# A change to a kernel

A Trainium2 kernel in raw Bass. Each change is traced through the code before it is run; then its result is given, and at the end why.

## The inputs

From the reference program:

~~~python
D_MODEL = 2048
BATCH = 1
SEQ = 256
DEPTH = 2
HEAD_DIM = 128
A_HEADS = 6
A_HALF = HEAD_DIM // 2
A_WIDTH = A_HEADS * HEAD_DIM
B_HEADS = 6
B_WIDTH = B_HEADS * HEAD_DIM
B_Q_RANK = 512
B_KV_RANK = 256
IDX_HEADS = 16
IDX_DIM = 64
TOPK_MAX = 256
C_GROUPS = 4
C_GROUP_DIM = 128
C_WIDTH = C_GROUPS * C_GROUP_DIM
CHUNK = 128
MIX_WIDTH = A_WIDTH + B_WIDTH + C_WIDTH
IN_SIZES = (A_WIDTH, A_WIDTH, A_WIDTH, B_Q_RANK, B_KV_RANK, IDX_DIM, IDX_HEADS, C_WIDTH, C_WIDTH)
IN_COLS = sum(IN_SIZES)
MEM_LEN = 256
X_HEADS = 4
X_DIM = 128
FFN_HIDDEN = ((-(-8 * D_MODEL // 3) + 255) // 256) * 256
REL_BUCKETS = 32
REL_MAX_DIST = 128
REL_HEADS = A_HEADS + B_HEADS
Q_BLOCK = 128
EPS = 1e-6
DEPTH_2 = 1
HEAD_DIM_2 = 64
N_Q_HEADS = D_MODEL // 128
N_KV_HEADS = 4
Q_PER_KV = N_Q_HEADS // N_KV_HEADS
ATTN_W = N_Q_HEADS * HEAD_DIM_2
KV_W = N_KV_HEADS * HEAD_DIM_2
WINDOW = 128
BLOCK = 128
SSM_W = D_MODEL // 2
GROUP = 16
N_GROUPS = SSM_W // GROUP
STATE = 64
NORM_EPS = 1e-6
def setup_inputs(seed=0):
    out = dict(first_inputs(seed))
    for name, value in second_inputs(seed + 1).items():
        if name != "x":
            out[name + "_2"] = value
    return out
def setup_inputs(seed=0):
    import zlib
    import numpy as np
    out = dict(_drawn_inputs(seed))
    spreads = {}
    factors = {'c_ln_g': 2.932,
     'c_ln_b': 6.368,
     'norm_w_2': 8.0,
     'q_norm_w_2': 8.0,
     'k_norm_w_2': 8.0,
     'sinks_2': 8.0,
     'A_re_2': 64.0,
     'A_im_2': 64.0,
     'log_dt_2': 64.0,
     'B_re_2': 64.0,
     'B_im_2': 64.0,
     'C_re_2': 64.0,
     'C_im_2': 64.0,
     'b_glu_2': 53.093}
    for name, (base, spread) in spreads.items():
        noise = np.random.default_rng([zlib.crc32(name.encode()), seed]).standard_normal(out[name].shape)
        drawn = base * np.exp(spread * noise) if base else spread * noise
        out[name] = __import__('jax').numpy.asarray(drawn.astype(out[name].dtype))
    for name, factor in factors.items():
        out[name] = (out[name] * factor).astype(out[name].dtype)
    return out
~~~

## The kernel

This version passes the check below. Parts that the changes do not touch are left out, as marked.

~~~python
import math
from contextlib import ExitStack
import concourse.bass as bass
import numpy as np
from concourse import mybir
F32 = mybir.dt.float32
F32R = mybir.dt.float32r
ALU = mybir.AluOpType
ACT = mybir.ActivationFunctionType
AX = mybir.AxisListType
P = 128
D = 2048
KD = D // P
T = 256
NT = T // P
L = 2
HA, HB, HX = 6, 6, 4
# ... lines 18 to 23 left out
KU = 2
W = 512
SLOTS = 4
WSLOT = KU * W
PACKED = ("va1",)
class Group:
# ... lines 30 to 36 stand in the diff
        self.blocks = width // P
def plan(specs):
    groups, unit = {}, 0
    for n, (name, kchunks, width, form) in enumerate(specs):
        groups[name] = Group(name, kchunks, width, form, unit, n)
        unit += groups[name].units
# ... lines 43 to 54 stand in the diff
LAYER += [("gate0", KD, W, "T"), ("up0", KD, W, "T")]
for _j in range(1, NJ):
    LAYER += [(f"gate{_j}", KD, W, "T"), (f"up{_j}", KD, W, "T")]
    LAYER += [(f"down{_j - 1}_{n}", 4, W, "T") for n in range(4)]
# ... lines 59 to 65 stand in the diff
    SECOND += [(f"ga{_n}", KD, W, "T"), (f"ap{_n}", 8, W, "T")]
SECOND += [("z0", KD, W, "C"), ("z1", KD, W, "C")]
SECOND += [(f"gs{_n}", KD, W, "T") for _n in range(4)]
for _n in range(2):
# ... lines 70 to 75 stand in the diff
def numbered(names):
    assert len(names) % 2 == 0, len(names)
    return {n: i for i, n in enumerate(names)}
def woven(groups, steps):
    units = [("unit", g, n) for g in groups for n in range(g.units)]
# ... lines 81 to 87 left out
MIX_ORDER = (2, 0, 1, 3)
def mixing_steps():
    ends, at = {}, 0
# ... lines 91 to 97 stand in the diff
    steps += [(at + 0.75 * n, "ix", n // 4, n % 4) for n in range(8)]
    steps += [(at + 6 + 0.75 * n, "top", 0, n, n + 1) for n in range(TOPK // 8)]
    steps += [(at + 12 + 1.2 * n, "top", 1, n, n + 1) for n in range(TOPK // 8)]
    for tag, at, pitch, late in (("b", ends["uk1"] + 2, 2.7, (1, 2, 3, 4)),
# ... lines 102 to 104 left out
        if tag == "a":
            spaced = [(p + (name in ("aT", "aV") and k == 5), n, name, k) for p, n, name, k in spaced]
            spaced = [(max(p, ends["va1"] + 1.6) if name == "aV" else p, n, name, k) for p, n, name, k in spaced]
        steps += [(p, name, k) for p, _, name, k in sorted(spaced, key=lambda e: (e[0], e[3], e[1]))]
# ... lines 109 to 117 stand in the diff
    if step in ("aL", "aT", "aV", "bL", "bT", "bV"):
        return [f"{step}{at[0]}"]
    if step in ("wL", "wT", "wV"):
# ... lines 121 to 137 left out
NCT = 8
def second_steps():
    steps = [(1, "head_rows"), (5, "head_turns")]
# ... lines 141 to 147 stand in the diff
        at += SG[name].units
        ends[name] = at
    steps = [(ends[name] + (3 if name == "ag0" else 1), "out", name) for name in names[:-1]] + \
        sorted(steps, key=lambda step: (step[0], step[-1] if len(step) == 3 else -1))
    for n, (name, at) in enumerate((("ag0", 4.5), ("ag1", 2.5))):
        steps += [(ends[name] + at, "silu", name), (ends[name] + at + 1.5, "ag_mul", n),
                  (ends[name] + at + 2.7, "ag_high", n), (ends[name] + at + 3.9, "ag_low", n)]
# ... lines 155 to 161 stand in the diff
        scan = [(0, "inputs", c, "re"), (1, "inputs", c, "im"), (11.9, "outputs", c), (12.9, "skip", c)]
        scan += [(0.6 + 0.6 * n, "back", c, n) for n in range(6)]
# ... lines 164 to 186 left out
    def __init__(self, layer, turn=None):
        self.layer, self.turn = layer, turn
    def n(self, kind, count):
        per, step, before = COUNTS[kind] if isinstance(kind, str) else (kind, 0, 0)
        if self.layer is None:
            return count
        value = self.layer * per + (before + count)
        return value if self.turn is None or not step else self.turn * step + value
# ... lines 195 to 213 left out
def build(nc, stream, x, mem, x_cols, mem_cols, params, rows, post_g, sparams, sinks, onehot, rel, b_rows, c_pack, out,
          toep_scratch, mem_scratch, turn_scratch, map_scratch, b_scratch, u_scratch):
    ctx = ExitStack()
    with ctx:
        place = [nc.sbuf_base + (-nc.sbuf_base) % 512]
        base = place[0]
        ctx.enter_context(nc.sbuf_tensor("arena", [P, (nc.sbuf_usable_end - base) // 4 - 16], F32))
        def at_offset(name, offset, shape, dt=F32):
            return nc.alloc_sbuf_tensor_at(name, shape, dt, offset=offset)
        def sb(name, shape, dt=F32):
            here = place[0]
            place[0] += (int(np.prod(shape[1:])) * 4 + 63) // 64 * 64
            assert place[0] <= nc.sbuf_usable_end - 64, (name, place[0])
            return at_offset(name, here, shape, dt)
        raw = [sb(f"raw{s}", [P, KU, W]) for s in range(SLOTS)]
        hi = [sb(f"hi{s}", [P, KU, W], F32R) for s in range(SLOTS)]
        lo = [sb(f"lo{s}", [P, KU, W], F32R) for s in range(SLOTS)]
        h = sb("h", [P, NT, D])
# ... lines 232 to 237 stand in the diff
        par_at = place[0]
        par = sb("par", [P, NPC])
# ... lines 240 to 250 left out
        lg = [at_offset(f"lg{n}", gpost_at + n * 4096, [P, 4, T]) for n in range(2)]
# ... lines 252 to 258 left out
        QA = sb("QA", [P, HA, T])
# ... lines 260 to 262 left out
        kaT = sb("kaT", [P, HA, T])
# ... lines 264 to 267 left out
        ckv = sb("ckv", [P, NT, 336])
# ... lines 269 to 284 left out
        rsb = sb("rsb", [P, T])
# ... lines 286 to 306 left out
        rsb2 = at_offset("rsb2", par_at, [P, T])
        rs_wide2 = at_offset("rs_wide2", par_at + 1024, [P, NT, P])
        m_at = row_at
        uT = at_offset("uT", m_at, [P, NCT, T])
# ... lines 311 to 347 left out
        acc = [ctx.enter_context(nc.psum_tensor(f"acc{n}", [P, NT, W], F32)) for n in range(2)]
        tp = [ctx.enter_context(nc.psum_tensor(f"tp{n}", [P, 4, T], F32)) for n in range(2)]
        accC = [a[:, :, :].rearrange("p a (b t) -> p (a b) t", t=T) for a in acc]
        def sem(name):
            return ctx.enter_context(nc.semaphore(name))
        raw_loaded = [sem(f"raw_loaded{s}") for s in range(SLOTS)]
# ... lines 354 to 359 stand in the diff
        tp_read = [sem(f"tp_read{n}") for n in range(2)]
# ... lines 361 to 401 left out
        cu_scaled = sem("cu_scaled")
        cu_ready = sem("cu_ready")
# ... lines 404 to 420 left out
        gated_c = sem("gated_c")
# ... lines 422 to 451 left out
        u_scaled = sem("u_scaled")
# ... lines 453 to 456 left out
        whole = sem("whole")
# ... lines 458 to 494 left out
        def flat(tensor):
# ... lines 496 to 502 stand in the diff
            return NARROW.get(u, W) if pos.layer in range(L) else W
# ... lines 504 to 510 left out
            return tp[turn % 2]
        def after_turn(eng, pos, turn):
# ... lines 513 to 519 stand in the diff
        SCALE_A, SCALE_B = 64 ** -0.5, P ** -0.5
        TWO_PI_HI = 6.28125
# ... lines 522 to 569 left out
                sp.dma_start(out[t * P:(t + 1) * P, 3 * W:4 * W], h[:, t, 3 * W:4 * W]).then_inc(out_stored, 16)
            sp.wait_ge(out_stored, 80)
# ... lines 572 to 578 stand in the diff
                        if also_read is not None:
                            also_read()
# ... lines 581 to 585 left out
                    pe.wait_ge(split_done, pos.n("unit", g.unit + n + 1 + SLOTS))
                    for k in range(g.ku):
                        c = n * g.ku + k
                        first, final = c == 0, c == g.kchunks - 1
                        high, low = part_of(hi[s], g, k), part_of(lo[s], g, k)
                        if g.form == "T":
                            for t in range(NT):
                                o = a[:, t, 0:g.width]
                                ah, al = a_h[:, c, t * P:(t + 1) * P], a_l[:, c, t * P:(t + 1) * P]
# ... lines 595 to 600 stand in the diff
                                wh, wl = hi[s][:, k, b * P:(b + 1) * P], lo[s][:, k, b * P:(b + 1) * P]
                                nc.tensor.matmul(o, wh, a_h[:, c, :], start=first and b % 2 == 0, stop=False,
                                                 skip_group_check=True)
                                nc.tensor.matmul(o, wh, a_l[:, c, :], start=False, stop=False, skip_group_check=True)
                                last = nc.tensor.matmul(o, wl, a_h[:, c, :], start=False, stop=final,
                                                        skip_group_check=True)
                    last.then_inc(unit_used, 1)
            def first_unit(pos, g, a_h, a_l):
                s = g.unit % SLOTS
                pe.wait_ge(acc_read[g.parity], pos.n("acc", g.turn + 1))
                pe.wait_ge(hi_done, g.unit + 1)
                for c in range(g.ku):
                    for b in range(g.blocks):
                        o, wh = accC[g.parity][:, b, :], hi[s][:, c, b * P:(b + 1) * P]
                        nc.tensor.matmul(o, wh, a_h[:, c, :], start=c == 0 and b % 2 == 0, stop=False,
                                         skip_group_check=True)
                        nc.tensor.matmul(o, wh, a_l[:, c, :], start=False, stop=False, skip_group_check=True)
                pe.wait_ge(split_done, g.unit + 1 + SLOTS)
# ... lines 619 to 622 left out
                last.then_inc(unit_used, 1)
            def last_product(pos, g, a_h, a_l, also_read=None):
                early = g.units - 2
# ... lines 626 to 628 left out
                for t in range(NT):
                    for n in range(early, g.units):
                        if n == 0 and t == 0:
                            pe.wait_ge(acc_read[g.parity], pos.n("acc", g.turn + 1))
# ... lines 633 to 635 left out
                        if t == 0:
                            pe.wait_ge(split_done, pos.n("unit", g.unit + n + 1 + SLOTS))
# ... lines 638 to 644 left out
                        if t == NT - 1:
                            last.then_inc(unit_used, 1)
# ... lines 647 to 654 left out
            def norm(pos, k, tag, turns):
                def part(q, ts):
# ... lines 657 to 672 left out
            def raw_norm(pos, k, tag, turns, g):
# ... lines 674 to 687 left out
                pe.wait_ge(acc_read[g.parity], pos.n("acc", g.turn + 1))
# ... lines 689 to 724 left out
            pe.sem_inc(unit_used, SLOTS)
            pe.wait_ge(const_ready, 1)
            pos = Pos(None)
            def mem_ready(n):
                pe.wait_ge(mem_half, n + 1)
                if n == 2:
                    pe.wait_ge(start_loaded, 32)
                    pe.wait_ge(acc_read[1], 1)
# ... lines 733 to 747 left out
            for n in range(MG["mem_k1"].units):
                product(pos, MG["mem_k1"], xh, xl, only=n, quad_ready=lambda q: pe.wait_ge(mem_split, q + 1))
            product(pos, MG["mem_v1"], xh, xl)
            for layer in range(L):
                pos = Pos(layer)
                ready = raw_norm(pos, 0, "pre", LTP, LG["cq"]) if layer else given_rows(pos)
                for step, *at in MIX:
# ... lines 755 to 800 left out
                    elif step == "aL":
# ... lines 802 to 808 stand in the diff
                                half = slice(64 * m, 64 * m + 64)
# ... lines 810 to 861 left out
                branch_products(pos, 0, "wo", xh, xl, lambda q: pe.wait_ge(mix_split, pos.n(4, q + 1)))
# ... lines 863 to 865 left out
                pe.wait_ge(acc_read[free.parity], pos.n("acc", free.turn + 1))
# ... lines 867 to 877 left out
                values = acc[LG["xq"].parity]
# ... lines 879 to 936 left out
            for step, *at in SMIX:
# ... lines 938 to 983 left out
                elif step == "inputs":
                    c, part = at
# ... lines 986 to 1029 left out
            def ahead(self, pos, g, limit=LU + SLOTS):
                while self.next < min(g.end + self.LEAD, limit):
                    self.split(pos, self.next)
                    self.next += 1
            def before(self, pos, g, n, limit):
                while self.next < min(g.unit + n + 1 + self.LEAD, limit):
                    self.split(pos, self.next)
                    self.next += 1
# ... lines 1038 to 1040 left out
        def _(act):
            def split(pos, u):
                s = u % SLOTS
                act.wait_ge(raw_loaded[s], pos.n("raw", 16 * (u // SLOTS + 1)))
                act.wait_ge(unit_used, pos.n("unit", u + 1))
# ... lines 1046 to 1048 left out
            def copy_group(pos, g, out, func=ACT.Copy):
# ... lines 1050 to 1052 left out
                nc.scalar.activation(out, a, func).then_inc(acc_read[g.parity], 1)
            def scaled_group(pos, g, out, func=ACT.Copy):
                units.ahead(pos, g)
                a = see_group(act, pos, g)
# ... lines 1057 to 1062 stand in the diff
                    if branch is not None:
                        hold(act, h_quads, pos.n(24, 8 * branch + 7 + t), passed)
# ... lines 1065 to 1138 left out
            for q in range(4):
                if q:
                    units.before(pos, MG["mem_k0"], (-3, -2, -1, 1)[q], MU)
                if q == 3:
                    act.wait_ge(toep_full, 1)
                    nc.scalar.activation(toep[:, :], acc[1][0:12, 0, 0:TOEP], ACT.Copy).then_inc(toep_copied, 1)
# ... lines 1145 to 1173 left out
            for q in range(4):
# ... lines 1175 to 1177 left out
                act.wait_ge(unit_used, g.unit + 2 * q + 2 + SLOTS)
# ... lines 1179 to 1181 left out
            def mem_values(l):
# ... lines 1183 to 1189 left out
                last.then_inc(acc_read[g.parity], 1)
# ... lines 1191 to 1209 left out
            for q in range(4):
                g = MG["mem_v1"]
                units.before(pos, g, 2 * q + 1, MU + SLOTS)
                act.wait_ge(unit_used, g.unit + 2 * q + 2 + SLOTS)
# ... lines 1214 to 1224 left out
            for layer in range(L):
# ... lines 1226 to 1234 left out
                for step, *at in MIX:
                    if step == "unit":
                        units.before(pos, *at, LU + SLOTS)
                    elif step == "out":
                        name = at[0]
                        out, func = {
# ... lines 1241 to 1245 left out
                            "va0": (va[:, :, 0:W], ACT.Copy), "va1": (va[:, :, W:HA * P], ACT.Copy),
                            "cv": (cv[:, :, :], ACT.Gelu_apprx_tanh),
# ... lines 1248 to 1262 stand in the diff
                            copy_group(pos, LG[name], out, func)
# ... lines 1264 to 1321 left out
                    elif step == "mix":
                        n = at[0]
                        s = MIX_ORDER.index(n)
                        if n == 3:
                            units.before(pos, LG["wo0"], 2, LU + SLOTS)
# ... lines 1327 to 1333 stand in the diff
                raw_norm(pos, 1, "xpre", LTP, lambda c: pcol("x_pre_g", c), LG["xq"])
# ... lines 1335 to 1364 left out
                def gate(pos, j):
# ... lines 1366 to 1374 left out
                    last.then_inc(acc_read[g.parity], 1)
# ... lines 1376 to 1399 left out
                else:
                    act.dma_start(craw[:, :, :, :].rearrange("p m s w -> p (m s w)"), c_pack).then_inc(craw_loaded, 16)
                    for j in range(1, NJ):
# ... lines 1403 to 1408 left out
                        if makes:
# ... lines 1410 to 1419 left out
                            last.then_inc(whole, 1)
# ... lines 1421 to 1461 left out
            def ahead(name):
                units.ahead(pos, SG[name], SU)
            def read_out(name, out, func=ACT.Copy):
# ... lines 1465 to 1467 left out
                nc.scalar.activation(out, a[:, :, :], func).then_inc(acc_read[g.parity], 1)
            def scaled_out(name, out, func=ACT.Copy):
# ... lines 1470 to 1474 left out
                last.then_inc(acc_read[g.parity], 1)
# ... lines 1476 to 1484 left out
            def mix_high(q):
                o = see_turn(act, pos, STP[f"mix{q}"])
                nc.scalar.activation(xh[:, 4 * q:4 * q + 4, :], o[:, :, :], ACT.Copy).then_inc(mix_hi, 1)
# ... lines 1488 to 1498 left out
            for step, *at in SMIX:
                if step == "unit":
# ... lines 1501 to 1514 stand in the diff
                elif step == "silu":
# ... lines 1516 to 1573 left out
                elif step == "b_spread":
# ... lines 1575 to 1579 left out
                        last = nc.scalar.activation(wide[:, :, 64 * q:64 * q + 64], b_part[:, :, :], ACT.Copy,
                                                    scale=spar[0:96, at_:at_ + 1])
# ... lines 1582 to 1588 stand in the diff
                elif step == "u_store":
# ... lines 1590 to 1598 left out
                elif step == "ys_high":
# ... lines 1600 to 1604 left out
                    nc.scalar.activation(ysh[:, half, :], uT[:, half, :], ACT.Copy).then_inc(ys_hi, 1)
            b_glu = SC["b_glu"].start
            for n in range(2):
# ... lines 1608 to 1615 left out
                last.then_inc(acc_read[g.parity], 1)
# ... lines 1617 to 1629 left out
        def _(dve):
            def split(pos, u):
                s = u % SLOTS
                dve.wait_ge(hi_done, pos.n("unit", u + 1))
# ... lines 1634 to 1656 left out
            def branch_out(pos, k, groups, add=False):
# ... lines 1658 to 1662 left out
                for n, g in enumerate(groups):
# ... lines 1664 to 1675 left out
                    part = y[:, :, n * W:(n + 1) * W]
# ... lines 1677 to 1679 left out
                    if not add and n < 3:
                        nc.vector.tensor_tensor(part[:, 1, :], a[:, 1, :], row_gain, ALU.mult).then_inc(y_taken, 1)
                        dve.wait_ge(first_squares, pos.n(6, 3 * k + n + 1))
                        nc.vector.tensor_tensor(part[:, 0, :], a[:, 0, :], row_gain, ALU.mult)\
                          .then_inc(acc_read[g.parity], 1)
                    elif not add:
# ... lines 1686 to 1691 left out
                        nc.vector.tensor_tensor(part[:, 1, :], a[:, 1, :], row_gain, ALU.mult)\
                          .then_inc(acc_read[g.parity], 1)
                    elif n < 2:
                        nc.vector.tensor_tensor(part, part, a[:, :, :], ALU.add).then_inc(acc_read[g.parity], 1)
                        dve.wait_ge(out_squares, pos.n(15, 5 * k + n + 1))
                        nc.vector.tensor_tensor(part, part, gains(n), ALU.mult)
                    elif n == 2:
                        nc.vector.tensor_tensor(part[:, 0, :], part[:, 0, :], a[:, 0, :], ALU.add).then_inc(y_third, 1)
                        nc.vector.tensor_tensor(part[:, 1, :], part[:, 1, :], a[:, 1, :], ALU.add)\
                          .then_inc(acc_read[g.parity], 1)
                    else:
                        nc.vector.tensor_tensor(part[:, 0, :], part[:, 0, :], a[:, 0, :], ALU.add).then_inc(y_half, 1)
# ... lines 1704 to 1706 left out
                        nc.vector.tensor_tensor(part[:, 1, :], part[:, 1, :], a[:, 1, :], ALU.add).then_inc(y_half, 1)
                        dve.drain().then_inc(acc_read[g.parity], 1)
# ... lines 1709 to 1744 left out
            def maxima(k, src, heads, S, scale):
                nc.vector.tensor_reduce(mx[k % 2][:, 0:heads], src, AX.X, ALU.max)
# ... lines 1747 to 1752 stand in the diff
                dve.sem_inc(tp_read[n], 1)
# ... lines 1754 to 1768 left out
            def mem_keys(l):
                g = MG[f"mem_k{l}"]
                a = see_group(dve, pos, g)
                nc.vector.tensor_tensor(memkv[:, l, 0, :].rearrange("p (b t) -> p b t", t=T), a[:, :, :],
                                        rsb[:, :].unsqueeze(1).to_broadcast([P, 4, T]), ALU.mult)\
                  .then_inc(acc_read[g.parity], 1)
            for q in range(4):
# ... lines 1776 to 1781 left out
                if q == 0:
                    dve.wait_ge(in_roots, NT)
                    nc.vector.tensor_copy(rs_wide[:, :, :], rs.unsqueeze(2).to_broadcast([P, NT, P])).then_inc(mem_spread, 1)
                if q == 2:
                    for t in range(NT):
                        o = see_turn(dve, pos, MTP[f"rsb{t}"])
                        nc.vector.tensor_copy(rsb[:, t * P:(t + 1) * P], o[:, 0, 0:P])\
                          .then_inc(tp_read[MTP[f"rsb{t}"] % 2], 1)
# ... lines 1790 to 1853 left out
            for layer in range(L):
# ... lines 1855 to 1867 left out
                for step, *at in MIX:
# ... lines 1869 to 1874 left out
                    elif step == "rsb":
                        for t in range(NT):
                            o = see_turn(dve, pos, LTP[f"rsb{t}"])
# ... lines 1878 to 1892 stand in the diff
                            nc.vector.tensor_scalar(cq[:, t, :], cq[:, t, :], lrs[:, t:t + 1], None, ALU.mult)
                            nc.vector.tensor_scalar(ckv[:, t, 0:2 * P], ckv[:, t, 0:2 * P], lrs[:, 2 + t:3 + t], None, ALU.mult)
# ... lines 1895 to 1927 left out
                    elif step == "top":
                        i, first, final = at
# ... lines 1930 to 2028 left out
                    elif step == "c":
                        o = see_turn(dve, pos, LTP["c"])
                        for t in range(NT):
# ... lines 2032 to 2046 stand in the diff
                        if n == 3:
                            units.before(pos, LG["wo0"], 2, LU + SLOTS)
# ... lines 2049 to 2095 left out
                def across(pos, j):
                    dve.wait_ge(x_hi, pos.n("hi", HIS[f"h{j}"] + 1))
                    o = tp[LTP[f"h{j}"] % 2]
                    high, low = (h2h, h2l) if j == NJ - 1 else (hTh, hTl)
                    nc.vector.tensor_tensor(low[:, :, :], o[:, :, :], high[:, :, :].bitcast(F32), ALU.subtract)\
                      .then_inc(tp_read[LTP[f"h{j}"] % 2], 1)
                def gate(pos, j):
# ... lines 2103 to 2112 left out
                    last.then_inc(acc_read[g.parity], 1)
                    dve.drain().then_inc(gated, 1)
                def down(pos, j):
                    for n in range(4):
# ... lines 2117 to 2126 left out
                        nc.vector.tensor_tensor(y[:, :, n * W:(n + 1) * W], y[:, :, n * W:(n + 1) * W], a[:, :, :],
                                                ALU.add).then_inc(acc_read[g.parity], 1)
# ... lines 2129 to 2141 left out
                else:
                    def make_maps(part):
                        gain = [ssm[:, 1 + m, :].unsqueeze(2).to_broadcast([P, 4 * NCT, 32]) for m in range(2)]
                        first, other = ctmp[0][:, :, :], ctmp[1][:, :, :]
# ... lines 2146 to 2158 left out
                    for j in range(1, NJ):
# ... lines 2160 to 2165 left out
                        elif c < NCT:
                            units.before(pos, g, 3, LU + SLOTS)
                            dve.wait_ge(whole, c + 1)
# ... lines 2169 to 2191 left out
            def ahead(name):
                units.ahead(pos, SG[name], SU)
# ... lines 2194 to 2198 left out
            nc.vector.tensor_copy(rs_wide2[:, :, :], rs.unsqueeze(2).to_broadcast([P, NT, P])).then_inc(rs_spread, 1)
# ... lines 2200 to 2208 left out
            for t in range(NT):
                o = see_turn(dve, pos, STP[f"rsb{t}"])
                nc.vector.tensor_copy(rsb2[:, t * P:(t + 1) * P], o[:, 0, 0:P]).then_inc(tp_read[STP[f"rsb{t}"] % 2], 1)
            ahead("kv")
            after_group(dve, pos, SG["kv"])
            def by_rows(name, out):
                g = SG[name]
                a = see_group(dve, pos, g)
                return nc.vector.tensor_tensor(out, a[:, :, :], rsb2[:, :].unsqueeze(1).to_broadcast([P, 4, T]),
                                               ALU.mult).then_inc(acc_read[g.parity], 1)
            def head_rows():
# ... lines 2220 to 2222 left out
                nc.vector.tensor_reduce(qss[:, 32:40], sq.rearrange("p t (n d) -> p (t n) d", d=64), AX.X, ALU.add)\
                  .then_inc(q_squares, 1)
# ... lines 2225 to 2231 stand in the diff
                    keys = kv[:, t, 0:256].rearrange("p (g d) -> p g d", d=64)
                    roots_ = qrs[:, 32 + 4 * t:36 + 4 * t].unsqueeze(2).to_broadcast([P, 4, 64])
# ... lines 2234 to 2251 left out
            for step, *at in SMIX:
# ... lines 2253 to 2261 left out
                elif step == "w_weights":
# ... lines 2263 to 2269 left out
                    e = ze[k % 2][:, :, 0:S]
                    nc.vector.tensor_tensor(e, e, rc[k % 2].unsqueeze(2).to_broadcast([P, 4, S]), ALU.mult)\
# ... lines 2272 to 2289 stand in the diff
                          .then_inc(acc_read[g.parity], 1)
# ... lines 2291 to 2295 left out
                elif step == "ag_mul":
# ... lines 2297 to 2301 left out
                    part = attnT[:, 4 * n:4 * n + 4, :]
                    nc.vector.tensor_tensor(part, part, sg2[:, :, :], ALU.mult).then_inc(ag_mul, 1)
# ... lines 2304 to 2367 left out
            for n in range(2):
# ... lines 2369 to 2377 left out
                last.then_inc(acc_read[g.parity], 1)
# ... lines 2379 to 2391 left out
            for n in range(4):
# ... lines 2393 to 2402 left out
                part = y[:, :, n * W:(n + 1) * W]
# ... lines 2404 to 2407 left out
            for n in range(3):
# ... lines 2409 to 2411 left out
                part = h[:, :, n * W:(n + 1) * W]
# ... lines 2413 to 2416 left out
            part, a = h[:, :, 3 * W:4 * W], acc[g.parity]
# ... lines 2418 to 2421 left out
        def _(pool):
# ... lines 2423 to 2528 left out
            pool.dma_start(sink[:, :], sinks.to_broadcast([P, NQ])).then_inc(sink_loaded, 16)
# ... lines 2530 to 2546 left out
def units_of(w, group):
    w = np.asarray(w)
    k, width = w.shape
# ... lines 2550 to 2552 left out
    return out.reshape(group.units, P, KU * W)
def columns(v):
# ... lines 2555 to 2560 stand in the diff
    for n in range(3):
        blocks[f"qk{n}"] = w_in[:, n * W:(n + 1) * W]
    for name, lo_, hi_ in (("va0", 1536, 2048), ("va1", 2048, 2304), ("cq", 2304, 2816), ("ckv", 2816, 3152),
                           ("cu", 3152, 3664), ("cv", 3664, 4176)):
        blocks[name] = w_in[:, lo_:hi_]
    for tag, w in (("uq", a["b_w_uq"]), ("uk", a["b_w_uk"]), ("uv", a["b_w_uv"])):
        w = w[l].reshape(w.shape[1], -1)
# ... lines 2568 to 2573 stand in the diff
        rows = a["w_out"][l].reshape(4, D // 4, D)[list(MIX_ORDER)].reshape(D, D)
        blocks[f"wo{n}"] = rows[:, n * W:(n + 1) * W]
# ... lines 2576 to 2596 left out
def second_blocks(a):
    w_in, at, blocks = a["w_in_2"], 0, {}
    for names, width in ((["q0", "q1"], 1024), (["kv"], W), (["ag0", "ag1"], 1024), (["u0", "u1"], 1024),
                         (["z0", "z1"], 1024), ([f"ga{n}" for n in range(4)], D), ([f"gs{n}" for n in range(4)], D)):
# ... lines 2601 to 2606 stand in the diff
        blocks[f"out{n}"] = a["w_out_2"][:, cols]
        blocks[f"glu{'a' if n < 2 else 'b'}{n % 2}"] = a["w_glu_2"][:, cols]
    return blocks
def second_params(a):
    state = lambda v: np.asarray(v).reshape(32, P).T
    cols = {"norm_w": columns(a["norm_w_2"]), "mem_g": columns(a["mem_g"]), "q_w": np.tile(a["q_norm_w_2"], 2)[:, None],
# ... lines 2613 to 2615 left out
            "halves": np.tile(np.repeat(np.eye(2, dtype=np.float32), 16, axis=0), (4, 1))}
# ... lines 2617 to 2627 left out
def kernel(**inputs):
# ... lines 2629 to 2632 left out
    for l in range(L):
        blocks = layer_blocks(a, l)
# ... lines 2635 to 2666 left out
~~~

## The check

Each version is built for the chip and then run in the instruction-level simulator with its race detector on. The run must end, and the outputs must be finite and agree with the reference within bounds. A version can fail by a data race, a semaphore race, a deadlock, NaN or inf, wrong values, a read of memory that it has not written, or a refusal by the build. The simulator fills memory that was never written with NaN and refuses most reads of bytes that still belong to an earlier tile. The race detector takes semaphore waits and drains, with what follows from them, as order. Queue order serves between TensorE's matmuls and transposes, except in the row-tile case below; on another engine it does not order a compute instruction's write after an earlier compute instruction's read, whatever the distance. It also counts as data races, when nothing orders them, two engines on one PSUM bank and 32-partition quadrant, reads included; two matmuls from different row tiles of one tiling mode into one bank and quadrant; and two Pool instructions in which different Q7 cores both read or both write the same 16 partitions, the cores being counted from each operand's start partition. A wait on an engine's compute instruction covers its earlier compute instructions. Most reads of SBUF or PSUM bytes last written under another tensor's name are refused, padding included.

## Change 1, to the kernel above

~~~diff
--- before.py
+++ after.py
@@ -30,7 +30,8 @@
     def __init__(self, name, kchunks, width, form, unit, index):
         self.name, self.kchunks, self.width, self.form = name, kchunks, width, form
         self.unit, self.index = unit, index
-        self.ku = KU * W // width if name in PACKED else KU
+        self.packed = name in PACKED or form == "F"
+        self.ku = KU * W // width if self.packed else KU
         self.units = kchunks // self.ku
         self.parity, self.turn = index % 2, index // 2
         self.end = unit + self.units
@@ -43,12 +44,22 @@
     assert unit % SLOTS == 0 and len(specs) % 2 == 0
     return groups, unit
 NJ = FF // W
+def halves(specs, names):
+    for name, kchunks, width, form in specs:
+        if name in names:
+            yield from ((name + part, kchunks, width // 2, "F") for part in "ab")
+        else:
+            yield name, kchunks, width, form
+FOLDED = ("qk0", "qk1", "qk2", "cu", "u0", "u1")
+FOLDS = {name + part: 2 * n + (part == "b") for names in (FOLDED[:4], FOLDED[4:]) for n, name in enumerate(names)
+         for part in "ab"}
 START = [(f"mem_{a}{l}", KD, W, form) for l in range(L) for a, form in (("k", "C"), ("v", "T"))]
 MG, MU = plan(START)
 LAYER = [("cq", KD, W, "T"), ("ckv", KD, 336, "T"), ("qk0", KD, W, "C"), ("qi0", 4, W, "C"), ("uv1", 2, 256, "T"),
          ("qi1", 4, W, "C"), ("uv0", 2, W, "T"), ("qk1", KD, W, "C"), ("uq0", 4, W, "C"), ("uk0", 2, W, "C"),
          ("uq1", 4, 256, "C"), ("uk1", 2, 256, "C"), ("qk2", KD, W, "C"), ("va0", KD, W, "T"), ("va1", KD, 256, "T"),
          ("cv", KD, W, "T"), ("cu", KD, W, "C")]
+LAYER = list(halves(LAYER, FOLDED))
 MIXING = [name for name, *_ in LAYER]
 LAYER += [(f"wo{n}", KD, W, "T") for n in range(4)]
 LAYER += [("xq", KD, W, "C")] + [(f"xo{n}", 4, W, "T") for n in range(4)]
@@ -59,7 +70,7 @@
 LAYER += [(f"down{NJ - 1}_{n}", 4, W, "T") for n in range(4)]
 LG, LU = plan(LAYER)
 LN = len(LAYER)
-NARROW = {g.unit + n: g.width for g in LG.values() if g.name not in PACKED and g.width < W for n in range(g.units)}
+NARROW = {g.unit + n: g.width for g in LG.values() if not g.packed and g.width < W for n in range(g.units)}
 SECOND = [("q0", KD, W, "T"), ("q1", KD, W, "T"), ("kv", KD, W, "T"), ("u0", KD, W, "C"), ("u1", KD, W, "C")]
 SECOND += [("ag0", KD, W, "C"), ("ag1", KD, W, "C")]
 for _n in range(4):
@@ -70,6 +81,7 @@
     SECOND += [(f"glub{_n}", 8, W, "C"), (f"glua{_n}", 8, W, "C")]
 SECOND += [(f"sp{_n}", 8, W, "T") for _n in range(4)]
 SECOND += [(f"out{n}", KD, W, "T") for n in range(4)]
+SECOND = list(halves(SECOND, FOLDED))
 SECOND += [("end", 0, W, "T")] if len(SECOND) % 2 else []
 SG, SU = plan(SECOND)
 PAIRS = [(i, hp) for i in range(NT) for hp in range(3)]
@@ -91,7 +103,8 @@
     for name in MIXING:
         at += LG[name].units
         ends[name] = at
-    steps = [(ends[name] + (name not in ("ckv", "cu")), "out", name) for name in MIXING]
+    early = ("ckv", "cub", "qk1a", "qk1b")
+    steps = [(ends[name] + (name not in early), "out", name) for name in MIXING]
     steps += [(ends["cq"] + 2, "rs"), (ends["cq"] + 4, "rsb")]
     steps += [(ends["ckv"], "latents"), (ends["ckv"] + 3, "bq"), (ends["ckv"] + 3, "bkv")]
     at = ends["qi1"] + 2
@@ -109,9 +122,9 @@
     steps += [(ends["cv"] + 1.8, "v_stats"), (ends["cv"] + 2.9, "v_rows"), (ends["cv"] + 6, "c")]
     for t, at in enumerate((ends["va1"] + 7.7, ends["va1"] + 12.3)):
         steps += [(at, "oa_squares", t), (at + 1.6, "oa_scale", t)]
-    at = ends["cu"]
-    steps += [(at - 4, "mix", MIX_ORDER[0]), (at, "oa_across"), (at, "mix", MIX_ORDER[1]), (at, "mix", MIX_ORDER[2])]
-    steps = [step for step in steps if step[1:] != ("out", "cu")] + [(at, "out", "cu"), (at, "mix", MIX_ORDER[3])]
+    at = ends["cub"]
+    steps += [(at - 2, "mix", MIX_ORDER[0]), (at, "oa_across"), (at, "mix", MIX_ORDER[1]), (at, "mix", MIX_ORDER[2])]
+    steps = [step for step in steps if step[1:] != ("out", "cub")] + [(at, "out", "cub"), (at, "mix", MIX_ORDER[3])]
     return woven([LG[name] for name in MIXING], steps)
 MIX = mixing_steps()
 def turns_of(step, *at):
@@ -141,7 +154,8 @@
     for k in range(8):
         at = 6 + 2 * k
         steps += [(at, "wL", k), (at + 1, "wE", k), (at + 2, "w_weights", k), (at + 3, "wT", k), (at + 4, "wV", k)]
-    names = ["u0", "u1", "ag0", "ag1"] + [f"{a}{n}" for n in range(4) for a in ("ga", "ap")] + ["z0", "z1"]
+    names = ["u0a", "u0b", "u1a", "u1b", "ag0", "ag1"]
+    names += [f"{a}{n}" for n in range(4) for a in ("ga", "ap")] + ["z0", "z1"]
     names += ["gs0", "gs1", "gs2", "gs3"]
     at, ends = 0, {}
     for name in names:
@@ -155,7 +169,7 @@
     steps += [(ends[name] + 2.5, "silu", name) for name in ("z0", "z1")]
     steps += [(0, "turns", 0), (24, "stack", 0), (24.6, "turns", 1), (26, "b_spread", 0)]
     for n in range(2):
-        at = ends[f"u{n}"]
+        at = ends[f"u{n}b"]
         steps += [(at + 1.6, "u_high", n), (at + 2.6, "u_low", n), (at + (4, 6)[n], "u_store", n)]
     pitch = 12.2
     for c in range(NCT):
@@ -232,6 +246,7 @@
         x_at = place[0]
         xh = sb("xh", [P, KD, T], F32R)
         xl = sb("xl", [P, KD, T], F32R)
+        xhl = at_offset("xhl", x_at, [P, 2, KD, T], F32R)
         y_at = place[0]
         y = sb("y", [P, NT, D])
         mixT = at_offset("mixT", y_at, [P, KD, T])
@@ -354,6 +369,7 @@
         hi_done = sem("hi_done")
         split_done = sem("split_done")
         out_first = sem("out_first")
+        fold_half = sem("fold_half")
         unit_used = sem("unit_used")
         acc_read = [sem(f"acc_read{n}") for n in range(2)]
         tp_full = sem("tp_full")
@@ -496,7 +512,7 @@
             names = " ".join("abcd"[:len(tensor.shape) - 1])
             return tensor[tuple(slice(None) for _ in tensor.shape)].rearrange(f"p {names} -> p ({names})")
         def part_of(slot, g, k):
-            if g.name in PACKED:
+            if g.packed:
                 return flat(slot)[:, k * g.width:(k + 1) * g.width]
             return slot[:, k, 0:g.width]
         def width_of(pos, u):
@@ -513,7 +529,10 @@
             eng.wait_ge(tp_read[turn % 2], pos.n("turn2", turn // 2 + 2))
         def see_group(eng, pos, g):
             eng.wait_ge(unit_used, pos.n("unit", g.end + SLOTS))
-            return (accC if g.form == "C" else acc)[g.parity]
+            return (acc if g.form == "T" else accC)[g.parity]
+        def qk_part(name):
+            first = 4 * int(name[2]) + 2 * "ab".index(name[3])
+            return (QA if first < HA else kaT)[:, first % HA:first % HA + 2, :]
         def after_group(eng, pos, g):
             eng.wait_ge(acc_read[g.parity], pos.n("acc", g.turn + 2))
         passed = sem("passed")
@@ -572,7 +591,7 @@
         @block.tensor
         def _(pe):
             def product(pos, g, a_h, a_l, only=None, quad_ready=None, unit_ready=None, also_read=None):
-                a = (accC if g.form == "C" else acc)[g.parity]
+                a = (acc if g.form == "T" else accC)[g.parity]
                 for n in range(g.units) if only is None else (only,):
                     if n == 0:
                         pe.wait_ge(acc_read[g.parity], pos.n("acc", g.turn + 1))
@@ -595,6 +614,13 @@
                                 nc.tensor.matmul(o, ah, high, start=first, stop=False)
                                 nc.tensor.matmul(o, ah, low, start=False, stop=False)
                                 last = nc.tensor.matmul(o, al, high, start=False, stop=final)
+                        elif g.form == "F":
+                            for b in range(g.blocks):
+                                wh, wl = high[:, b * P:(b + 1) * P], low[:, b * P:(b + 1) * P]
+                                nc.tensor.matmul(a[:, 2 * b:2 * b + 2, :], wh, xhl[:, :, c, :], start=first, stop=False,
+                                                 skip_group_check=True)
+                                last = nc.tensor.matmul(a[:, 2 * b, :], wl, a_h[:, c, :], start=False, stop=final,
+                                                        skip_group_check=True)
                         else:
                             for b in range(g.blocks):
                                 o = a[:, b, :]
@@ -802,7 +828,8 @@
                         k = at[0]
                         i, hp = PAIRS[k]
                         if k == 0:
-                            after_group(pe, pos, LG["qk2"])
+                            for name in ("qk2a", "qk2b"):
+                                after_group(pe, pos, LG[name])
                         o = take_turn(pe, pos, LTP[f"aL{k}"])
                         for hh in range(2):
                             for m in range(2):
@@ -1057,6 +1084,10 @@
                 for t in range(NT):
                     last = nc.scalar.activation(out[:, t, :], a[:, t, 0:g.width], func, scale=rs[:, t:t + 1])
                 last.then_inc(acc_read[g.parity], 1)
+            def fold_out(pos, g, out):
+                units.ahead(pos, g, SU if pos.layer == L else LU + SLOTS)
+                a = see_group(act, pos, g).rearrange("p (b m) t -> p b m t", m=2)
+                nc.scalar.activation(out, a[:, :, 1, :], ACT.Copy).then_inc(fold_half, 1)
             def squares_in(pos, src, branch=None):
                 for t in range(NT):
                     act.drain()
@@ -1248,15 +1279,19 @@
                         }.get(name, (None, None))
                         if name == "cq":
                             act.wait_ge(in_roots, pos.n("norm", NT))
-                        if name == "cu":
-                            units.ahead(pos, LG[name])
-                            act.drain()
-                            units.before(pos, LG["wo0"], 1, LU + SLOTS)
-                            act.wait_ge(cu_scaled, pos.n(1, 1))
-                            nc.scalar.activation(lg[0][:, :, :], lg[0][:, :, :], ACT.Gelu_apprx_tanh)\
-                              .then_inc(cu_ready, 1)
-                        elif name in ("qk0", "qk1", "qk2"):
-                            units.ahead(pos, LG[name])
+                        if name in ("cua", "cub"):
+                            halves_ = [lg[0][:, 2 * n:2 * n + 2, :] for n in range(2)]
+                            if name == "cua":
+                                fold_out(pos, LG[name], halves_[0])
+                            else:
+                                act.wait_ge(cu_scaled, pos.n(2, 1))
+                                nc.scalar.activation(halves_[0], halves_[0], ACT.Gelu_apprx_tanh).then_inc(cu_ready, 1)
+                                fold_out(pos, LG[name], halves_[1])
+                                units.before(pos, LG["wo0"], 1, LU + SLOTS)
+                                act.wait_ge(cu_scaled, pos.n(2, 2))
+                                nc.scalar.activation(halves_[1], halves_[1], ACT.Gelu_apprx_tanh).then_inc(cu_ready, 1)
+                        elif name[:2] == "qk":
+                            fold_out(pos, LG[name], qk_part(name))
                         elif name in ("cq", "ckv", "va0", "va1", "cv"):
                             scaled_group(pos, LG[name], out, func)
                         else:
@@ -1327,7 +1362,7 @@
                         act.drain()
                         if n == 3:
                             act.wait_ge(gated_c, pos.n(1, 1))
-                        act.wait_ge(unit_used, pos.n("unit", LG["cu"].unit + 2 * s + 2 + SLOTS))
+                        act.wait_ge(unit_used, pos.n("unit", LG["cub"].unit + s + 1 + SLOTS))
                         nc.scalar.activation(xh[:, 4 * s:4 * s + 4, :], mixT[:, 4 * n:4 * n + 4, :], ACT.Copy)\
                           .then_inc(mix_hi, 1)
                 squares_out(pos, 0, [LG[f"wo{n}"] for n in range(4)])
@@ -1501,14 +1536,18 @@
                     units.before(pos, *at, SU)
                 elif step == "out":
                     name = at[0]
-                    n = int(name[-1])
-                    if name in ("ga0", "ga1", "ga2", "ga3"):
+                    if name[0] == "u":
+                        n = 2 * int(name[1]) + "ab".index(name[2])
+                        fold_out(pos, SG[name], uT[:, 2 * n:2 * n + 2, :])
+                    elif name in ("ga0", "ga1", "ga2", "ga3"):
+                        n = int(name[-1])
                         if n:
                             after_group(act, pos, SG[f"ap{n - 1}"])
                         else:
                             act.wait_ge(ag_mul, 2)
                         gate_out(name, sgr[:, :, :])
                     elif name in ("gs0", "gs1", "gs2", "gs3"):
+                        n = int(name[-1])
                         if n == 0:
                             after_group(act, pos, SG["ap3"])
                         gate_out(name, gsv[:, :, n * W:(n + 1) * W])
@@ -1582,7 +1621,7 @@
                     last.then_inc(b_spread, 1)
                 elif step == "u_high":
                     n = at[0]
-                    act.wait_ge(u_scaled, n + 1)
+                    act.wait_ge(u_scaled, 2 * n + 2)
                     if n:
                         act.wait_ge(u_stored, 32)
                     nc.scalar.activation(u_half[0][:, :, :], uT[:, 4 * n:4 * n + 4, :], ACT.Copy).then_inc(u_hi, 1)
@@ -1747,6 +1786,16 @@
                 dve.drain()
                 nc.vector.tensor_scalar(nmx[k % 2][:, 0:heads], mx[k % 2][:, 0:heads], -scale, None, ALU.mult)\
                   .then_inc(max_ready, 1)
+            def folded(pos, g, out, rows):
+                a = see_group(dve, pos, g).rearrange("p (b m) t -> p b m t", m=2)
+                dve.wait_ge(fold_half, pos.n(8, FOLDS[g.name] + 1))
+                nc.vector.tensor_tensor(out, out, a[:, :, 0, :], ALU.add).then_inc(acc_read[g.parity], 1)
+                dve.drain()
+                return nc.vector.tensor_tensor(out, out, rows[:, :].unsqueeze(1).to_broadcast([P, 2, T]), ALU.mult)
+            def gate_c(pos, n):
+                dve.wait_ge(cu_ready, pos.n(2, n + 1))
+                part = mixT[:, 12 + 2 * n:14 + 2 * n, :]
+                return nc.vector.tensor_tensor(part, part, lg[0][:, 2 * n:2 * n + 2, :], ALU.mult)
             dve.sem_inc(split_done, SLOTS)
             for n in range(2):
                 dve.sem_inc(acc_read[n], 1)
@@ -1878,15 +1927,8 @@
                             nc.vector.tensor_copy(rsb[:, t * P:(t + 1) * P], o[:, 0, 0:P])\
                               .then_inc(tp_read[LTP[f"rsb{t}"] % 2], 1)
                         dve.drain()
-                    elif step == "out" and at[0] in ("qk0", "qk1", "qk2"):
-                        g = LG[at[0]]
-                        a = see_group(dve, pos, g)
-                        for out_, first, final in {"qk0": [(QA[:, 0:4, :], 0, 4)],
-                                                   "qk1": [(QA[:, 4:6, :], 0, 2), (kaT[:, 0:2, :], 2, 4)],
-                                                   "qk2": [(kaT[:, 2:6, :], 0, 4)]}[at[0]]:
-                            last = nc.vector.tensor_tensor(out_, a[:, first:final, :], rsb[:, :].unsqueeze(1)
-                                                           .to_broadcast([P, final - first, T]), ALU.mult)
-                        last.then_inc(acc_read[g.parity], 1)
+                    elif step == "out" and at[0][:2] == "qk":
+                        folded(pos, LG[at[0]], qk_part(at[0]), rsb)
                     elif step == "latents":
                         dve.wait_ge(lat_roots, pos.n(1, 1))
                         for t in range(NT):
@@ -2032,15 +2074,15 @@
                             last = nc.vector.tensor_tensor(mixT[:, 12:16, t * P:(t + 1) * P], o[:, :, t * P:(t + 1) * P],
                                                            row[:, BR["b_s"]].rearrange("p (g t) -> p g t", t=P), ALU.add)
                         last.then_inc(tp_read[LTP["c"] % 2], 1)
-                    elif step == "out" and at[0] == "cu":
-                        a = see_group(dve, pos, LG["cu"])
-                        nc.vector.tensor_tensor(lg[0][:, :, :], a[:, :, :], rsb[:, :].unsqueeze(1).to_broadcast([P, 4, T]),
-                                                ALU.mult).then_inc(acc_read[LG["cu"].parity], 1)
+                    elif step == "out" and at[0][:2] == "cu":
+                        n = "ab".index(at[0][2])
+                        if n:
+                            gate_c(pos, 0)
+                        folded(pos, LG[at[0]], lg[0][:, 2 * n:2 * n + 2, :], rsb)
                         dve.drain().then_inc(cu_scaled, 1)
-                        units.before(pos, LG["wo0"], 1, LU + SLOTS)
-                        dve.wait_ge(cu_ready, pos.n(1, 1))
-                        nc.vector.tensor_tensor(mixT[:, 12:16, :], mixT[:, 12:16, :], lg[0][:, :, :], ALU.mult)\
-                          .then_inc(gated_c, 1)
+                        if n:
+                            units.before(pos, LG["wo0"], 1, LU + SLOTS)
+                            gate_c(pos, 1).then_inc(gated_c, 1)
                     elif step == "mix":
                         n = at[0]
                         s = MIX_ORDER.index(n)
@@ -2225,7 +2267,7 @@
                 dve.wait_ge(q_roots, 1)
                 rows_ = flat(qt).rearrange("p (n d) -> p n d", d=64)
                 nc.vector.tensor_tensor(rows_, rows_, qrs[:, 0:32].unsqueeze(2).to_broadcast([P, 32, 64]), ALU.mult)
-                units.before(pos, SG["u0"], 3, SU)
+                units.before(pos, SG["u0a"], 3, SU)
                 dve.drain()
                 dve.wait_ge(q_roots, 2)
                 for t in range(NT):
@@ -2272,18 +2314,19 @@
                       .then_inc(weights_ready, 1)
                 elif step == "out":
                     name = at[0]
-                    n = int(name[-1])
-                    if name in ("u0", "u1"):
-                        by_rows(name, uT[:, 4 * n:4 * n + 4, :])
+                    if name[0] == "u":
+                        n = 2 * int(name[1]) + "ab".index(name[2])
+                        folded(pos, SG[name], uT[:, 2 * n:2 * n + 2, :], rsb2)
                         dve.drain().then_inc(u_scaled, 1)
                     elif name in ("ag0", "ag1"):
                         by_rows(name, sg2[:, :, :])
                         dve.drain().then_inc(ag_scaled, 1)
                     elif name in ("z0", "z1"):
+                        n = int(name[-1])
                         by_rows(name, zs[:, 4 * n:4 * n + 4, :])
                         dve.drain().then_inc(z_scaled, 1)
                     elif name in ("ap0", "ap1", "ap2", "ap3"):
-                        g = SG[name]
+                        g, n = SG[name], int(name[-1])
                         after_group(dve, pos, SG[f"ga{n}"])
                         a = see_group(dve, pos, g)
                         nc.vector.tensor_tensor(y[:, :, n * W:(n + 1) * W], sgr[:, :, :], a[:, :, :], ALU.mult)\
@@ -2555,6 +2598,11 @@
     return np.asarray(v).reshape(-1, P).T
 def across(rows):
     return np.asarray(rows).T.reshape(KD, P, T).transpose(1, 0, 2).reshape(P, KD * T)
+def halved(blocks):
+    for name in FOLDED:
+        if name in blocks:
+            whole = blocks.pop(name)
+            blocks[name + "a"], blocks[name + "b"] = whole[:, :W // 2], whole[:, W // 2:]
 def layer_blocks(a, l):
     w_in = a["w_in"][l]
     blocks = {}
@@ -2568,6 +2616,7 @@
         blocks[f"{tag}0"], blocks[f"{tag}1"] = w[:, :W], w[:, W:]
     w = a["b_w_qidx"][l].reshape(W, -1)
     blocks["qi0"], blocks["qi1"] = w[:, :W], w[:, W:]
+    halved(blocks)
     blocks["xq"] = a["x_wq"][l].reshape(D, W)
     xo = a["x_wo"][l].reshape(W, D)
     for n in range(4):
@@ -2601,6 +2650,7 @@
         for n, name in enumerate(names):
             blocks[name] = w_in[:, at + n * W:at + (n + 1) * W]
         at += width
+    halved(blocks)
     for n in range(4):
         cols = slice(n * W, (n + 1) * W)
         blocks[f"ap{n}"], blocks[f"sp{n}"] = a["w_attn_proj_2"][:, cols], a["w_ssm_proj_2"][:, cols]
~~~

### Trace

1. Hunks in order.
- `Group`: form "F" is packed; width 256 gives `ku` = 4, 4 units for 16 chunks.
- `halves`, `FOLDS`: qk0..qk2, cu, u0, u1 each split into a/b. FOLDS gives qk0a..cub = 0..7 and u0a..u1b = 0..3.
- `NARROW` skips packed groups.
- `mixing_steps`: `early` list, cub positions, first "mix" at `at - 2`.
- `second_steps`: new names.
- `xhl` aliases `xh` and `xl` at `x_at`.
- New semaphore `fold_half`.
- `part_of`, `see_group`, `product`: F uses `accC`; new matmul pair; `qk_part`.
- PE `aL`: waits for qk2a and qk2b.
- ACT: `fold_out`, cu branch, mix wait, u branch, `u_scaled` count.
- DVE: `folded`, `gate_c`, and the qk, cu and u branches.
- Host: `halved`.

2. Plan counts. LAYER gains 4 groups and SECOND gains 2, so both lengths keep their parity. Unit totals are unchanged (8 = 4 + 4). Indices: cq 0, ckv 1, qk0a 2, qk0b 3, qi0 4, uv1 5, qi1 6, uv0 7, qk1a 8, qk1b 9, uq0 10, uk0 11, uq1 12, uk1 13, qk2a 14, qk2b 15, va0 16, va1 17, cv 18, cua 19, cub 20, wo0 21. Later groups shift by an even number and keep their `acc` parity. Ends: cq 8, ckv 16, qk0a 20, qk0b 24, qi0 26, uv1 27, qi1 29, uv0 30, qk1a 34, qk1b 38, uq0 40, uk0 41, uq1 43, uk1 44, qk2a 48, qk2b 52, va0 60, va1 64, cv 72, cua 76, cub 80.

3. Matmul shape and written-bits. `a[:, 2b:2b+2, :]` is 512 fp32, exactly bank b of `acc`. The moving operand `xhl[:, :, c, :]` is [128, 2, 256] with an outer step of 4096 elements. With `start=first`, the first matmul clears the bank's bits and writes all 512 columns, setting them. The second, `a[:, 2b, :]` with `start=False`, adds `wl`·`xh`. The Trainium skill, "PSUM — Partial Sum Buffer", states that a matmul without the first flag adds where the bit is set. Half m=0 then holds wh·xh + wl·xh, and half m=1 holds wh·xl. Their sum equals the old three products.

4. Is the read through `xhl` refused as bytes written under another name? The printed ACT lines write `xh[:, 4*s:4*s+4, :]` and `xh[:, 4*q:4*q+4, :]`, and the old products read `a_h`, `a_l`, passed as `xh`, `xl`. `xh` is 16·256·4 = 16384 bytes with no padding, so `xl` starts at `x_at` + 16384, which is `xhl[:, 1]`. The addresses are right. The tensor, however, comes from `nc.alloc_sbuf_tensor_at("xhl", ...)`, a separate tensor with its own name. No hunk writes through `xhl`, and `xh` and `xl` remain `sb("xh")` and `sb("xl")`; they are not redefined as views of `xhl`. The first F matmul, qk0a unit 0 (layer unit 16, c = 0, b = 0), therefore reads 512 elements per partition whose last writer used `xh` or `xl`. The check refuses most reads of bytes last written under another tensor's name. The enclosing arena does not close this, since `xhl` is a distinct name from the writer's. This read happens on every schedule.

5. What precedes that read? cq and ckv run unchanged products. Their "out" positions are 9 and 16, as before. Nothing changed executes a new access ahead of qk0a unit 0, because `fold_out` and `folded` first wait on `unit_used` ≥ `g.end + SLOTS`.

6. PSUM bank sharing in the fold. ACT reads m=1 of both banks and increments `fold_half` on that instruction. DVE waits on `fold_half` ≥ `pos.n(8, FOLDS + 1)` before reading m=0, so the two engines are ordered. Layer 0 uses values 1..8, layer 1 uses 9..16, and the second part, if its `pos.layer` is 2, uses 17..20; that `Pos` line is left out. ACT issues the folds in FOLDS order. `acc_read` increments on DVE's add, which follows ACT's read, so PE's reuse of the bank is covered for both readers.

7. Are QA and kaT complete when `aL` reads them? `folded` increments `acc_read` on the add. It then drains and does the scaling multiply, which in the qk branch carries no increment and no drain. PE waits with `after_group` for qk2a and qk2b. For qk2a, the qk2b add comes later on DVE and covers the qk2a multiply. For qk2b, `qk_part` gives first = 10, so `kaT[:, 4:6, :]`, and its multiply comes after the increment PE waits on. Pair k = 2 (hp = 2) would read those heads. Before issuing it PE has waited on `split_done` for later va0 or va1 units, or on turn semaphores from DVE, and a wait on a later DVE instruction covers the multiply. The positions of `aL` lie in left-out lines, so this possible race is not settled. It would in any case come after layer unit 52.

8. Early "out" for qk1a (34) and qk1b (38). `fold_out` calls `units.ahead` first, which splits up to `g.end + LEAD`, and then waits on units already split. DVE's `folded` has no such call. It waits for `unit_used` through unit 33, and DVE must have split that unit by then. The "unit" steps placed ahead of position 34 do that, as they did for the old early cu step. No cycle shows in the printed lines.

9. The cu chain. `cu_scaled` now increments twice per layer and ACT waits on `pos.n(2, 1)` and `pos.n(2, 2)`. `cu_ready` also increments twice and `gate_c` waits on n+1. At cub, ACT applies gelu to half 0, which needs DVE's cua step at position 77. DVE runs `gate_c(0)`, then `folded` waits on `fold_half` 8, and ACT reaches that without needing anything further from DVE. `gated_c` increments once, and covers the earlier `gate_c(0)`.

10. Mix overwrite of `xh`. Both cua and cub read all 16 chunks. cub unit s reads chunks 4s..4s+3, and the wait `cub.unit + s + 1 + SLOTS` means that unit is done; cua finished earlier in PE order. For s = 0 at position 78 it needs unit 76, which is already split. For s = 3 it needs 84, the end of cub. The DVE wait for `xl` is in left-out lines.

11. Second part. `u_scaled` counts 4, and `u_high` waits on 2 and 4, which matches. `uT` pairs are 0:2, 2:4, 4:6 and 6:8. `halved` splits the columns at 256, consistent with `qk_part`: qk1a is QA 4:6 and qk1b is kaT 0:2.

12. Weighing. The read of `xh` and `xl` bytes through the new name `xhl` in step 4 is certain, and it is met at layer unit 16 of layer 0. The unsignalled multiply on `kaT[:, 4:6, :]` in step 7 is only possible and lies later. The build should accept the 3-D moving operand of 512 elements. The forecast is a refused read of bytes last written under another tensor's name.

Verdict before the run: it reads memory that it has not written, or goes out of bounds (chance of passing: 10 in 100).

### Result

The version read memory that it had not written, or went out of bounds.

~~~text
RuntimeError: Attempt to read data for sbuf tensor xhl_64 (id: 22) accessed memory that's potentially conflicting with
  - xh_62 (line 236, 
~~~

## Trying a fix

Step 4 found this fault. The message, cut after "line 236, ", names `xhl_64` as the reader and `xh_62` as the conflicting owner. One name must own both halves, so `xh` and `xl` become views of `xhl`, which covers every writer at once.

~~~diff
--- before.py
+++ after.py
@@ -245,7 +245,6 @@
         h = sb("h", [P, NT, D])
         x_at = place[0]
-        xh = sb("xh", [P, KD, T], F32R)
-        xl = sb("xl", [P, KD, T], F32R)
-        xhl = at_offset("xhl", x_at, [P, 2, KD, T], F32R)
+        xhl = sb("xhl", [P, 2, KD, T], F32R)
+        xh, xl = xhl[:, 0, :, :], xhl[:, 1, :, :]
         y_at = place[0]
         y = sb("y", [P, NT, D])
~~~

Every write through `xh` or `xl` now belongs to `xhl`, so the folded matmul reads bytes of its own name. The addresses and the 32768 bytes stay as they were. The printed uses only slice these names, which a view allows; a left-out line that needs a tensor object would break the build. The unsignalled multiply of step 7 could still race, though a later DVE wait likely covers it. A pass is more likely than not. Chance of passing: 77 in 100.

The patched version passed the check.

The pass confirms that the shared name ends the refusal and that the left-out uses accept views; the patched version was not run on a chip. The patch only quieted the check: by the code, addresses, instructions and waits are as before. It gives up no part of the change. The multiply on `kaT[:, 4:6, :]` still carries no increment; the forecast's later DVE wait is a guess at left-out lines.

## Why change 1 failed

The deciding rule is in the check's statement: most reads of bytes last written under another tensor's name are refused, even where the addresses are right. Before the change there was no `xhl`, and the products read `xh` and `xl` under the writers' own names. Only the checker objects: by the code, the refused and the patched version address the same bytes in the same order (not run on a chip).

The trace in hindsight. Step 4 decided it, with the right cause and byte count. The unsignalled multiply on `kaT[:, 4:6, :]` in step 7 remains in the patched version, since the repair touches only the allocation; the race detector raised nothing there, which settles that doubt for the check alone. The pass also agrees with the second part's `fold_half` values in step 6, the absence of a cycle in step 8 and the `xl` wait in step 10. Steps 6, 7, 8 and 10 rested in part on left-out lines, as did step 4's claim on the writers. The build accepted the 512-element moving operand, as step 12 expected.

To carry over. When a change adds a tensor with `at_offset` over buffers that are already live, list who last wrote those bytes and under which name before its first read; for most reads, the check wants a combined view for reading to be a view of the same tensor the writers use.
